# A change to a kernel

A Trainium2 kernel in Tile. Each change is traced through the code before it is run; then its result is given, and at the end why.

## The inputs

From the reference program:

~~~python
D_MODEL = 1024
BATCH = 1
SEQ = 1024
DEPTH = 1
HEAD_DIM = 64
N_Q_HEADS = 8
N_KV_HEADS = 2
Q_REP = N_Q_HEADS // N_KV_HEADS
ATTN_WIDTH = N_Q_HEADS * HEAD_DIM
KV_WIDTH = N_KV_HEADS * HEAD_DIM
WINDOW = 128
ATTN_BLOCK = 128
N_GMLP_GROUPS = 8
GMLP_WIDTH = D_MODEL - ATTN_WIDTH
GMLP_GROUP_DIM = GMLP_WIDTH // N_GMLP_GROUPS
CHUNK = 128
MIX_WIDTH = ATTN_WIDTH + GMLP_WIDTH
IN_WIDTH = ATTN_WIDTH + 2 * KV_WIDTH + 2 * GMLP_WIDTH
N_EXPERTS = 32
TOP_K = 4
D_FF = D_MODEL
SWIGLU_LIMIT = 7.0
SWIGLU_ALPHA = 1.702
MOE_BLOCK = 128
LN_EPS = 1e-5
DEEPNORM_ALPHA = (2.0 * DEPTH) ** 0.25
DEEPNORM_BETA = (8.0 * DEPTH) ** -0.25
NEG_INF = -1e30
kernel_name = "hybrid_swa_sink_gmlp_moe_deepnorm"
~~~

The reference program's inputs, by name, type and shape:

~~~text
x: float32 [1, 1024, 1024]
w_in: float32 [1, 1024, 1792]
b_in: float32 [1, 1792]
sinks: float32 [1, 8]
ln_v_g: float32 [1, 512]
ln_v_b: float32 [1, 512]
w_spatial: float32 [1, 8, 128, 128]
b_spatial: float32 [1, 8, 128]
w_out: float32 [1, 1024, 1024]
b_out: float32 [1, 1024]
ln1_g: float32 [1, 1024]
ln1_b: float32 [1, 1024]
w_router: float32 [1, 1024, 32]
b_router: float32 [1, 32]
w_gate: float32 [1, 32, 1024, 1024]
b_gate: float32 [1, 32, 1024]
w_up: float32 [1, 32, 1024, 1024]
b_up: float32 [1, 32, 1024]
w_down: float32 [1, 32, 1024, 1024]
b_down: float32 [1, 32, 1024]
ln2_g: float32 [1, 1024]
ln2_b: float32 [1, 1024]
~~~

## The kernel

This version passes the check below. Parts that the changes do not touch are left out, as marked.

~~~python
import math
from contextlib import ExitStack
import concourse.bass as bass
import concourse.tile as tile
from concourse import mybir
from concourse._compat import with_exitstack
F32 = mybir.dt.float32
F32R = mybir.dt.float32r
F16 = mybir.dt.float16
I32 = mybir.dt.int32
AF = mybir.ActivationFunctionType
OP = mybir.AluOpType
AX = mybir.AxisListType
PSUM = bass.MemoryType.PSUM
DRAM = bass.MemoryType.DRAM
S, D, NB = 1024, 1024, 8
ALPHA = 2.0 ** 0.25
EPS = 1e-5
NEG = -1e30
SENT = -3.0e38
BIG = 3.0e38
NE = 32
LIMIT = 7.0
HS, WS, ZS = 2.0 ** 4, 2.0 ** 10, 2.0 ** 8
G2S = 2.0 ** 11
CAP = [256, 244, 216, 204, 192, 186, 180, 172, 164, 160, 154, 150, 148, 144, 140, 136,
       132, 130, 126, 124, 120, 118, 114, 110, 106, 104, 102, 98, 96, 92, 88, 80]
ORDER = [r for i in range(NE // 2) for r in (i, NE - 1 - i)]
CAP = [CAP[r] for r in ORDER]
NFL = NE * 12
class Layer:
    def __init__(self, tc, ctx, a):
        self.tc, self.nc, self.a = tc, tc.nc, a
        self.base = ctx.enter_context(tc.tile_pool(name="base", bufs=1))
        self.dram = ctx.enter_context(tc.tile_pool(name="dram", bufs=1, space=DRAM))
    def consts(self):
        nc, p, a = self.nc, self.base, self.a
        self.iden = p.tile([128, 128], F32, name="iden")
        ones = p.tile([128, 128], F32, name="ones")
        nc.gpsimd.memset(ones, 1.0)
        nc.gpsimd.affine_select(self.iden, ones, pattern=[[-1, 128]], compare_op=OP.is_equal, fill=0.0,
                                base=0, channel_multiplier=1)
        self.amask = p.tile([128, 2, 128], F32, name="amask")
        nc.gpsimd.memset(self.amask, 0.0)
        nc.gpsimd.affine_select(self.amask[:, 0], self.amask[:, 0], pattern=[[1, 128]], compare_op=OP.is_gt,
                                fill=NEG, base=0, channel_multiplier=-1)
        nc.gpsimd.affine_select(self.amask[:, 1], self.amask[:, 1], pattern=[[-1, 128]], compare_op=OP.is_ge,
                                fill=NEG, base=0, channel_multiplier=1)
        self.i4 = p.tile([128, 32], F32, name="i4")
        nc.gpsimd.tensor_copy(self.i4, self.iden[:, 0:32])
        for g in range(1, 4):
            nc.gpsimd.tensor_add(self.i4, self.i4, self.iden[:, 32 * g:32 * g + 32])
        self.mhalf = p.tile([128, 8], F32, name="mhalf")
        nc.gpsimd.memset(self.mhalf, -0.5)
        self.iden16 = p.tile([128, 128], F16, name="iden16")
        nc.gpsimd.tensor_copy(self.iden16, self.iden)
        self.ones16 = p.tile([128, 128], F16, name="ones16")
        nc.gpsimd.memset(self.ones16, 1.0)
        self.below = p.tile([128, 128], F16, name="below")
        nc.gpsimd.affine_select(self.below, self.ones16, pattern=[[1, 128]], compare_op=OP.is_gt, fill=0.0,
                                base=0, channel_multiplier=-1)
        self.iota1 = p.tile([128, 256], F16, name="iota1")
        nc.gpsimd.iota(self.iota1, pattern=[[1, 256]], base=1, channel_multiplier=0,
                       allow_small_or_imprecise_dtypes=True)
        self.dummy = p.tile([128, 2], F32, name="dummy")
        nc.gpsimd.iota(self.dummy[:, 0:1], pattern=[[1, 1]], base=S, channel_multiplier=1,
                       allow_small_or_imprecise_dtypes=True)
        nc.gpsimd.tensor_scalar(self.dummy[:, 1:2], self.dummy[:, 0:1], -1.0, None, op0=OP.mult)
        self.tri = p.tile([96, 32], F32, name="tri")
        self.ibd = p.tile([96, 96], F32, name="ibd")
        nc.sync.dma_start(self.ibd, a["slots"])
        for g in range(3):
            gs = slice(32 * g, 32 * g + 32)
            nc.gpsimd.affine_select(self.tri[gs], ones[gs, 0:32], pattern=[[-1, 32]], compare_op=OP.is_gt,
                                    fill=0.0, base=0, channel_multiplier=1)
        self.ecol = p.tile([32, 1], F16, name="ecol")
        nc.gpsimd.iota(self.ecol, pattern=[[1, 1]], base=0, channel_multiplier=1,
                       allow_small_or_imprecise_dtypes=True)
        self.LG = p.tile([128, NB, 36], F32, name="LG")
        nc.gpsimd.memset(self.LG, SENT)
        self.T8 = p.tile([128, NB, 8], F32, name="T8")
        nc.gpsimd.memset(self.T8, SENT)
        self.M = p.tile([128, NB, NE], F16, name="M")
        self.cum = p.tile([128, NB + 1, NE], F16, name="cum")
        nc.gpsimd.memset(self.cum[:, 0], 0.0)
        self.TS = p.tile([96, NB, 128], F16, name="TS")
        self.FH = p.tile([128, NB], F32, name="FH")
        self.htab = self.dram.tile([S + 128, 2 * D], F16, name="htab")
        self.h32 = self.dram.tile([S + 128, D], F32, name="h32")
        self.acc = self.dram.tile([S + 128, D], F32, name="acc")
    def load_consts_a(self):
        nc, p, a = self.nc, self.keep, self.a
        self.bT = p.tile([128, 9], F32, name="bT")
        nc.gpsimd.dma_start(self.bT, a["b_t"])
        self.sink = p.tile([128, 8], F32, name="sink")
        nc.gpsimd.dma_start(self.sink, a["sink"].to_broadcast([128, 8]))
    def row(self, pool, name, n, eng=None):
        t = pool.tile([128, n], F32, name=name)
        (eng or self.nc.gpsimd).dma_start(t, self.a[name].to_broadcast([128, n]))
        return t
    def phase_a(self):
        tc, nc, a = self.tc, self.nc, self.a
        p = self.keep
        pa = self.pa
        ps = self.psa
        self.q = p.tile([128, 4, S], F32, name="q")
        self.kbd = p.tile([128, 2, S], F32, name="kbd")
        self.v = p.tile([128, NB, 128], F32, name="v")
        self.u = p.tile([128, 4, S], F32, name="u")
        self.g = p.tile([128, NB, 512], F32, name="g")
        nc.gpsimd.memset(self.kbd[0:64, 1], 0.0)
        nc.gpsimd.memset(self.kbd[64:128, 0], 0.0)
        zero = pa.tile([128, S], F32, name="zero")
        nc.gpsimd.memset(zero, 0.0)
        nc.gpsimd.dma_start(self.htab[S:], zero.bitcast(F16))
        nc.gpsimd.dma_start(self.h32[S:], zero)
        nc.gpsimd.dma_start(self.acc[S:], zero)
        xh, xl = {}, {}
        def load_x(h):
            xr = pa.tile([128, 8, 512], F32, name="raw", bufs=1)
            for k in range(0, 8, 2):
                nc.sync.dma_start(xr[:, k:k + 2], a["x_t"][h, :, k:k + 2])
            return xr
        def split_x(h, xr, k):
            t = pa.tile([128, 512], F32R, name="xh", bufs=10)
            nc.scalar.activation(t, xr[:, k], AF.Copy)
            xh[h, k] = t
            l = pa.tile([128, 512], F32R, name="xl", bufs=10)
            nc.vector.tensor_sub(l, xr[:, k], t.bitcast(F32))
            xl[h, k] = l
        def load_w(pc):
            kind, c0, n = pc
            if kind == "T":
                w = pa.tile([128, 8, 128 * n], F32, name="rw", bufs=2)
                for i in range(n):
                    nc.sync.dma_start(w[:, :, 128 * i:128 * i + 128], a["w_t"][c0 + i])
            else:
                w = pa.tile([128, 8, 320], F32, name="rw", bufs=2)
                nc.sync.dma_start(w, a["w_m"][c0])
            return w
        def split_w(pc, w):
            n = w.shape[2]
            wh = pa.tile([128, 8, n], F32R, name="wh", bufs=2)
            wl = pa.tile([128, 8, n], F32R, name="wl", bufs=2)
            for k in range(0, 8, 4):
                nc.scalar.activation(wh[:, k:k + 4], w[:, k:k + 4], AF.Copy)
                nc.vector.tensor_sub(wl[:, k:k + 4], w[:, k:k + 4], wh[:, k:k + 4].bitcast(F32))
            return wh, wl
        PIECES = [("T", 0, 2), ("T", 2, 2), ("T", 4, 1), ("M", 0, 0), ("M", 1, 0), ("T", 5, 2), ("T", 7, 2)]
        seq = [(h, pc) for h in range(2) for pc in PIECES]
        self.bvg = self.row(pa, "b_vg", 640)
        self.lvg = self.row(pa, "ln_vg", 512)
        self.lvb = self.row(pa, "ln_vb", 512)
        raw = {0: load_w(PIECES[0])}
        xr = {0: load_x(0)}
        raw[1] = load_w(PIECES[1])
        W = {0: split_w(PIECES[0], raw[0])}
        for k in range(8):
            split_x(0, xr[0], k)
        def t_chunk(h, pc, i, wh, wl):
            c = pc[1] + i
            pt = ps.tile([128, 512], F32, name="pt", bufs=4)
            cs = slice(128 * i, 128 * i + 128)
# ... lines 164 to 176 left out
        def m_block(h, pc, t, wh, wl):
            b = 4 * h + t
            pm = ps.tile([128, 512], F32, name="pt", bufs=4)
            ts = slice(128 * t, 128 * t + 128)
            for k in range(8):
                nc.tensor.matmul(pm[:, :320], xh[h, k][:, ts], wh[:, k], start=(k == 0), stop=False)
                nc.tensor.matmul(pm[:, :320], xl[h, k][:, ts], wh[:, k], start=False, stop=False)
                nc.tensor.matmul(pm[:, :320], xh[h, k][:, ts], wl[:, k], start=False, stop=(k == 7))
            if pc[1] == 0:
                nc.vector.tensor_add(self.v[:, b], pm[:, :128], self.bvg[:, :128])
                nc.vector.tensor_add(self.g[:, b, :192], pm[:, 128:320], self.bvg[:, 128:320])
            else:
                nc.vector.tensor_add(self.g[:, b, 192:], pm[:, :320], self.bvg[:, 320:])
                nc.scalar.activation(self.g[:, b], self.g[:, b], AF.Gelu_apprx_tanh)
                self.ln_v(b)
        for i, (h, pc) in enumerate(seq):
            if i + 1 < len(seq):
                if i + 1 == len(PIECES):
                    split_x(1, xr[1], 0)
                    split_x(1, xr[1], 1)
                W[i + 1] = split_w(seq[i + 1][1], raw.pop(i + 1))
            if i + 2 < len(seq):
                raw[i + 2] = load_w(seq[i + 2][1])
            if i == 1:
                xr[1] = load_x(1)
            wh, wl = W.pop(i)
            if pc[0] == "T":
                for j in range(pc[2]):
                    t_chunk(h, pc, j, wh, wl)
            else:
                for t in range(4):
                    m_block(h, pc, t, wh, wl)
            if i + 1 == len(PIECES):
                for k in range(2, 8):
                    split_x(1, xr[1], k)
    def ln_v(self, b):
        nc, pa = self.nc, self.pa
        g = self.g[:, b].rearrange("p (a d) -> p a d", d=64)
        st = pa.tile([128, 4, 8], F32, name="lnst", bufs=2)
        sq = pa.tile([128, 8, 64], F32, name="lnsq", bufs=2)
        def bc(x):
            return x[:, :, None].to_broadcast([128, 8, 64])
# ... lines 219 to 228 left out
    def phase_b(self):
        tc, nc, a = self.tc, self.nc, self.a
        pb, ps = self.pb, self.psb
        woh = pb.tile([128, 8, D], F32R, name="woh")
        wol = pb.tile([128, 8, D], F32R, name="wol")
        wsT = pb.tile([128, 8, 128], F32, name="wsT")
# ... lines 235 to 238 left out
        bs = pb.tile([128, 4, 128], F32, name="bs")
# ... lines 240 to 244 left out
        wr = pb.tile([128, 8, 32], F32, name="wr")
        nc.gpsimd.dma_start(wr, a["w_r"])
        def wo_piece(n):
            w = pb.tile([128, 8, 128], F32, name="t4k", bufs=3)
            nc.sync.dma_start(w, a["w_o"][n])
            return w
        def wo_split(n, w):
            cs = slice(128 * n, 128 * n + 128)
            nc.scalar.activation(woh[:, :, cs], w, AF.Copy)
            nc.vector.tensor_sub(wol[:, :, cs], w, woh[:, :, cs].bitcast(F32))
        P, ST, MX, XB, H = {}, {}, {}, {}, {}
        def load_xb(b):
            x = pb.tile([128, D], F32, name="xb", bufs=2)
            nc.sync.dma_start(x, a["x"][b])
            nc.scalar.mul(x, x, ALPHA)
            nc.gpsimd.tensor_add(x, x, bout)
            XB[b] = x
        PT, PO, PG, MH, HT, PL, TK = {}, {}, {}, {}, {}, {}, {}
        def scores(b):
# ... lines 264 to 267 left out
            s = P[b] = pb.tile([128, 4, 2, 256], F32, name="s", bufs=1)
            st = ST[b] = pb.tile([128, 5, 8], F32, name="st", bufs=2)
            for c in range(4):
                pp = ps.tile([128, 2, 256], F32, name="psc", bufs=2)
# ... lines 272 to 284 left out
        def weigh(b):
            nk = 256 if b else 128
            s, st = P[b], ST.pop(b)
            nc.vector.tensor_add(st[:, 4], st[:, 3], st[:, 2])
            nc.vector.reciprocal(st[:, 4], st[:, 4])
            for i in range(8):
                nc.vector.tensor_scalar(s[:, i // 2, i % 2, :nk], s[:, i // 2, i % 2, :nk], st[:, 4, i:i + 1], None,
                                        op0=OP.mult)
        def blocks(b):
            return [(0, b - 1), (1, b)] if b else [(0, b)]
        def turn(b):
            s = P.pop(b)
            for i, kb in blocks(b):
                for z in range(2):
                    pp = ps.tile([128, 4, 128], F32, name="pst", bufs=2)
                    for c in range(4):
                        nc.tensor.transpose(pp[:, c], s[:, c, z, 128 * i:128 * i + 128], self.iden)
                    t = PT[b, i, z] = pb.tile([128, 4, 128], F32, name="pT", bufs=4)
                    nc.scalar.copy(t, pp)
        def attend(b):
            mh, ml = MX[b]
            po = ps.tile([128, 4, 128], F32, name="pso", bufs=2)
            n = len(blocks(b))
            for i, kb in blocks(b):
                for z in range(2):
                    nc.tensor.matmul(po[64 * z:64 * z + 64], self.v[:, kb, 64 * z:64 * z + 64], PT.pop((b, i, z)),
                                     start=(i == 0), stop=(i == n - 1))
            nc.scalar.copy(mh[:, 0:4], po)
            nc.vector.tensor_sub(ml[:, 0:4], po, mh[:, 0:4].bitcast(F32))
        def gate(b):
            mh = pb.tile([128, 8, 128], F32R, name="mh", bufs=2)
            ml = pb.tile([128, 8, 128], F32R, name="ml", bufs=2)
            MX[b] = mh, ml
            pg = ps.tile([128, 4, 128], F32, name="pso", bufs=2)
# ... lines 319 to 323 left out
            sg = pb.tile([128, 4, 128], F32, name="sg", bufs=1)
# ... lines 325 to 328 left out
        def out_mm(b, n):
            mh, ml = MX[b]
            cs = slice(512 * n, 512 * n + 512)
            po = PO[b, n] = ps.tile([128, 512], F32, name="psp", bufs=2)
            for k in range(8):
                nc.tensor.matmul(po, mh[:, k], woh[:, k, cs], start=(k == 0), stop=False)
                nc.tensor.matmul(po, ml[:, k], woh[:, k, cs], start=False, stop=False)
                nc.tensor.matmul(po, mh[:, k], wol[:, k, cs], start=False, stop=(k == 7))
        def out_add(b, n):
            x = XB[b]
            cs = slice(512 * n, 512 * n + 512)
            nc.vector.tensor_add(x[:, cs], PO.pop((b, n)), x[:, cs])
            if n == 0:
                HT[b] = pb.tile([128, 2, 6], F32, name="bn", bufs=2), pb.tile([128, 4], F32, name="mv", bufs=2)
            nc.vector.bn_stats(HT[b][0][:, n], x[:, cs])
            if n:
                self.scale1(*HT[b])
        def norm1(b):
            x = XB[b]
            st, mv = HT.pop(b)
            self.scale2(mv)
            nc.scalar.activation(x, x, AF.Identity, scale=mv[:, 2:3], bias=mv[:, 3:4])
            nc.gpsimd.tensor_mul(x, x, l1g)
        def norm2(b):
            h = XB[b]
            nc.vector.tensor_add(h, h, l1b)
            hi = pb.tile([128, 2, D], F16, name="t4k", bufs=3)
# ... lines 356 to 361 left out
            ha = pb.tile([128, D], F32, name="t4k", bufs=3)
            nc.gpsimd.tensor_scalar(ha, h, ALPHA, None, op0=OP.mult)
            nc.sync.dma_start(self.acc[rows], ha)
        def route1(b):
            h = XB.pop(b)
            hT = H[b] = pb.tile([128, 8, 128], F32, name="t4k", bufs=3)
            for n in range(2):
                pp = ps.tile([128, 4, 128], F32, name="pst", bufs=2)
                for c in range(4):
                    k = 4 * n + c
                    nc.tensor.transpose(pp[:, c], h[:, 128 * k:128 * k + 128], self.iden)
                nc.scalar.copy(hT[:, 4 * n:4 * n + 4], pp)
        def route2(b):
            hT = H.pop(b)
            pl = ps.tile([128, 512], F32, name="psc", bufs=2)
            for k in range(8):
                gs = slice(32 * (k % 4), 32 * (k % 4) + 32)
                nc.tensor.matmul(pl[gs, :128], wr[:, k], hT[:, k], start=(k < 4), stop=(k >= 4),
                                 tile_position=(0, 32 * (k % 4)))
            lp = PL[b] = pb.tile([128, 128], F32, name="lp", bufs=1)
            nc.vector.tensor_copy(lp, pl[:, :128])
        def route3(b):
            p2 = ps.tile([128, 512], F32, name="psc", bufs=2)
# ... lines 385 to 387 left out
            t8 = pb.tile([128, 8], F32, name="t8", bufs=2)
            nc.vector.max(t8, lg)
            gt = pb.tile([128, 44], F32, name="gt", bufs=1)
# ... lines 391 to 394 left out
            mr = pb.tile([128, 36], F32, name="mr", bufs=2)
# ... lines 396 to 400 left out
        def route4(b):
            gt, mk = TK.pop(b), self.M[:, b]
            p3 = ps.tile([128, 512], F32, name="psc", bufs=2)
            nc.tensor.matmul(p3[:, :32], self.below, mk, start=True, stop=False)
            nc.tensor.matmul(p3[:, :32], self.ones16, self.cum[:, b], start=False, stop=True)
            nc.vector.reciprocal(gt[:, 34:35], gt[:, 33:34])
            nc.vector.scalar_tensor_tensor(gt[:, 0:32], gt[:, 0:32], gt[:, 34:35], mk, op0=OP.mult, op1=OP.mult)
            sk = TK[b] = pb.tile([128, 96], F16, name="sk", bufs=2)
            nc.vector.tensor_copy(sk[:, 32:64], gt[:, 0:32])
            nc.vector.tensor_sub(gt[:, 0:32], gt[:, 0:32], sk[:, 32:64])
            nc.vector.tensor_scalar(sk[:, 64:96], gt[:, 0:32], G2S, None, op0=OP.mult)
            nc.vector.scalar_tensor_tensor(sk[:, 0:32], p3[:, :32], 1.0, mk, op0=OP.add, op1=OP.mult)
        def route5(b):
            p4 = ps.tile([128, 1024], F16, name="psc", bufs=2)
            nc.tensor.transpose(p4[:96, :128], TK.pop(b), self.iden16)
            nc.vector.tensor_copy(self.TS[:, b], p4[:96, :128])
        w = [wo_piece(0), wo_piece(1)]
        load_xb(0)
        scores(0)
        for n in range(8):
            wo_split(n, w[n])
            if n + 2 < 8:
                w.append(wo_piece(n + 2))
        weigh(0)
        gate(0)
        turn(0)
        attend(0)
        load_xb(1)
        for b in range(NB + 2):
            def do(f, blk, *x):
                if 0 <= blk < NB:
                    f(blk, *x)
            do(scores, b + 1)
            do(norm1, b - 1)
            do(route2, b - 2)
            do(out_mm, b, 0)
            do(weigh, b + 1)
            do(out_add, b, 0)
            do(route3, b - 2)
            do(gate, b + 1)
            do(norm2, b - 1)
            do(out_mm, b, 1)
            do(turn, b + 1)
            do(route4, b - 2)
            do(out_add, b, 1)
            do(route1, b - 1)
            do(attend, b + 1)
            do(route5, b - 2)
            if b:
                do(load_xb, b + 1)
    def rank(self):
        nc, p, ps = self.nc, self.pm, self.psr
        self.V = p.tile([128, NB, NE, 4], F16, name="V")
        nc.gpsimd.memset(self.V[:, :, :, 1:2], 1.0)
        nc.gpsimd.iota(self.V[:, :, :, 0:1], pattern=[[128, NB], [0, NE], [0, 1]], base=0, channel_multiplier=1,
                       allow_small_or_imprecise_dtypes=True)
        self.PP = p.tile([128, NB, NE], F16, name="PP")
        w = p.tile([96, 8], F32, name="rkw")
        row = p.tile([128, NE], F32, name="crow")
        tot = p.tile([128, 3, NE], F16, name="tot")
        nc.vector.tensor_copy(tot, self.cum[:, NB:NB + 1].to_broadcast([128, 3, NE]))
        pr = ps.tile([128, 512], F32, name="pr", bufs=2)
        nc.tensor.matmul(pr[:, :NE], self.ones16, tot[:, 0], start=True, stop=True)
        nc.tensor.matmul(pr[:96, 64:65], tot.rearrange("p a e -> p (a e)"), self.ones16[:, 0:1], start=True, stop=True)
        nc.vector.tensor_copy(row, pr[:, :NE])
        nc.vector.tensor_copy(w[:, 0:1], pr[:96, 64:65])
        eq = p.tile([96, NE], F32, name="eq")
        nc.vector.scalar_tensor_tensor(eq, row[:96], w[:, 0:1], self.tri, op0=OP.is_equal, op1=OP.mult)
        nc.vector.scalar_tensor_tensor(eq, row[:96], w[:, 0:1], eq, op0=OP.is_gt, op1=OP.add,
                                       accum_out=w[:, 1:2])
        perm = p.tile([96, 96], F16, name="perm")
        nc.vector.tensor_scalar(perm, self.ibd, w[:, 1:2], None, op0=OP.is_equal)
        cnt = p.tile([32, 1], F16, name="cnt")
        nc.vector.tensor_copy(cnt, w[:32, 0:1])
        pe = ps.tile([128, 512], F32, name="pr", bufs=2)
        nc.tensor.matmul(pe[0:1, 0:32], self.ecol, perm[0:32, 0:32], start=True, stop=True)
        nc.tensor.matmul(pe[0:1, 32:64], cnt, perm[0:32, 0:32], start=True, stop=True)
        self.slot_e = p.tile([1, NE], I32, name="slot_e")
        nc.vector.tensor_copy(self.slot_e, pe[0:1, 0:32])
        self.slot_c = p.tile([1, NE], F32, name="slot_c")
        nc.vector.tensor_copy(self.slot_c, pe[0:1, 32:64])
        for g in range(2):
            pv = ps.tile([128, 4, 128], F32, name="pv", bufs=2)
            for i in range(4):
                nc.tensor.matmul(pv[:, i, :96], self.TS[:, 4 * g + i], perm, start=True, stop=True)
            nc.vector.tensor_copy(self.PP[:, 4 * g:4 * g + 4], pv[:, :, 0:32])
            for i in range(2):
                nc.vector.tensor_copy(self.V[:, 4 * g:4 * g + 4, :, 2 + i], pv[:, :, 32 + 32 * i:64 + 32 * i])
    def moe(self):
        tc, nc, a, pm, ps = self.tc, self.nc, self.a, self.pw, self.psm
        E, BI, IDX, GW, XG, XT, HID, YT = {}, {}, {}, {}, {}, {}, {}, {}
        def subs(j):
            n = CAP[j]
            return [(0, min(n, 128))] + ([(128, n - 128)] if n > 128 else [])
        def onehot(j):
            n = CAP[j]
            oh = OH[j] = pm.tile([128, NB, n], F16, name="oh", bufs=1)
            nc.vector.tensor_tensor(oh, self.iota1[:, None, :n].to_broadcast([128, NB, n]),
                                    self.PP[:, :, j:j + 1].to_broadcast([128, NB, n]), op=OP.is_equal)
        def rows_of(j):
            oh = OH.pop(j)
            pt = ps.tile([128, 512], F32, name="pt", bufs=2)
            for i, (o, m) in enumerate(subs(j)):
                p4 = PT[j, o] = pt[:, 4 * i:4 * i + 4]
                for b in range(NB):
                    nc.tensor.matmul(p4[:m], oh[:, b, o:o + m], self.V[:, b, j], start=(b == 0), stop=(b == NB - 1))
        def index(j):
            for o, m in subs(j):
                t = pm.tile([128, 4], F32, name="ixf", bufs=4)
                nc.vector.tensor_copy(t[:m], PT.pop((j, o))[:m])
                ix = IDX[j, o] = pm.tile([128, 1], I32, name="ix", bufs=10)
                nc.vector.scalar_tensor_tensor(t[:m, 0:1], t[:m, 1:2], self.dummy[:m, 1:2], t[:m, 0:1],
                                               op0=OP.mult, op1=OP.add)
                nc.vector.tensor_scalar(ix[:m], t[:m, 0:1], self.dummy[:m, 0:1], None, op0=OP.add)
                gw = GW[j, o] = pm.tile([128, 1], F32, name="gw", bufs=10)
                nc.vector.scalar_tensor_tensor(gw[:m], t[:m, 3:4], 1.0 / G2S, t[:m, 2:3], op0=OP.mult, op1=OP.add)
        def gather(j):
            for o, m in subs(j):
                x = XG[j, o] = pm.tile([128, 2 * D], F16, name="xg", bufs=4)
                nc.gpsimd.indirect_dma_start(out=x[:m], out_offset=None, in_=self.htab,
                                             in_offset=bass.IndirectOffsetOnAxis(ap=IDX[j, o][:m], axis=0))
        XP = {}
        def xpose(j, o, m):
            if o == 0:
                XT[j] = pm.tile([128, 2, 8, CAP[j]], F16, name="xt", bufs=2)
            x = XG.pop((j, o))
            for z in range(2):
                pt = XP[j, o, z] = ps.tile([128, 8, 128], F16, name="pt", bufs=2)
                for k in range(8):
                    nc.tensor.transpose(pt[:, k, :m], x[:m, z * D + 128 * k:z * D + 128 * k + 128],
                                        self.iden16[:m, :m])
        def xcopy(j, o, m):
            for z in range(2):
                nc.scalar.copy(XT[j][:, z, :, o:o + m], XP.pop((j, o, z))[:, :, :m])
        pieces, at = [], {}
        for s in range(NE + 1):
            if s == NE:
                pieces += [(None, 0, 0)] * 2
            for hf in range(2):
                for kind, j in (("g", s), ("u", s), ("d", s - 1)):
                    if 0 <= j < NE:
                        at[kind, j, hf] = len(pieces)
                        pieces.append((kind, j, hf))
        RAW, W, OH, PT, PG = {}, {}, {}, {}, {}
        nfl = [0]
        self.FL = self.pm.tile([128, NFL], F32, name="FL")
        def load(i):
            if not 0 <= i < len(pieces):
                return
            kind, j, hf = pieces[i]
            if kind is None:
                return
            if j not in E:
                E[j] = nc.sync.value_load(self.slot_e[0:1, j:j + 1], min_val=0, max_val=NE - 1)
                BI[j] = pm.tile([128, 24], F32, name="bi", bufs=3)
                nc.sync.dma_start(BI[j], a["b_e"][bass.ds(E[j], 1)].rearrange("o p c -> p (o c)"))
            src = a["w_" + kind][bass.ds(E[j], 1), hf].rearrange("o p k c -> p (o k) c")
            for z in range(2):
                w = RAW[i, z] = pm.tile([128, 4, 512], F32, name="raw", bufs=6)
                nc.sync.dma_start(w, src[:, 4 * z:4 * z + 4])
        def hi(i, z):
            if z == 0:
                W[i] = pm.tile([128, 2, 8, 512], F16, name="wsp", bufs=4)
            nc.scalar.activation(W[i][:, 0, 4 * z:4 * z + 4], RAW[i, z], AF.Copy, scale=WS)
        def lo(i, z):
            t = W[i][:, :, 4 * z:4 * z + 4]
            nc.vector.scalar_tensor_tensor(t[:, 1], RAW.pop((i, z)), WS, t[:, 0], op0=OP.mult, op1=OP.subtract,
                                           accum_out=self.FL[:, nfl[0]:nfl[0] + 1])
            nfl[0] += 1
        def mm(out, w, x, fc):
            n = 0
            for k in range(8):
                for wz, xz in ((0, 0), (0, 1), (1, 0)):
                    nc.tensor.matmul(out, w[:, wz, k, 128 * fc:128 * fc + 128], x[:, xz, k], start=(n == 0), stop=(n == 23))
                    n += 1
        def bc(t, c0, nf, n):
            return t[:, c0:c0 + nf, None].to_broadcast([128, nf, n])
        def groups(j):
            nf = 4 if CAP[j] <= 128 else 2
            return [(f, nf) for f in range(0, 4, nf)]
        def multiply(i):
            kind, j, hf = pieces[i]
            n = CAP[j]
            w = W.pop(i)
            x = (HID if kind == "d" else XT)[j]
            for f, nf in groups(j):
                pt = ps.tile([128, 512], F32, name="p" + kind, bufs=2)
                pt = PG[kind, j, hf, f] = pt[:, :nf * n].rearrange("p (f n) -> p f n", n=n)
                for q in range(nf):
                    mm(pt[:, q], w, x, f + q)
        GV, UV = {}, {}
        def glu1(j, hf, f, nf):
            n = CAP[j]
            c = 4 * hf + f
            if c == 0:
                HID[j] = pm.tile([128, 2, 8, n], F16, name="hid", bufs=2)
            pg, pu = PG.pop(("g", j, hf, f)), PG.pop(("u", j, hf, f))
            def tmp(nm):
                return pm.tile([128, 512], F32, name=nm, bufs=2)[:, :nf * n].rearrange("p (f n) -> p f n", n=n)
            gv, uv = GV[j, c], UV[j, c] = tmp("gv"), tmp("uv")
            nc.vector.scalar_tensor_tensor(gv, pg, 1.0 / (HS * WS), bc(BI[j], c, nf, n), op0=OP.mult, op1=OP.add)
            nc.vector.tensor_scalar(gv, gv, LIMIT, None, op0=OP.min)
            nc.vector.scalar_tensor_tensor(uv, pu, 1.0 / (HS * WS), bc(BI[j], 8 + c, nf, n), op0=OP.mult, op1=OP.add)
            nc.vector.tensor_scalar(uv, uv, LIMIT, -LIMIT, op0=OP.min, op1=OP.max)
        def glu2(j, c):
            nc.scalar.activation(GV[j, c], GV[j, c], AF.Gelu_apprx_sigmoid)
        def glu3(j, c):
            nc.vector.scalar_tensor_tensor(UV[j, c], UV[j, c], 1.0, GV[j, c], op0=OP.add, op1=OP.mult)
        def glu4(j, c, nf):
            nc.scalar.activation(HID[j][:, 0, c:c + nf], UV[j, c], AF.Copy, scale=ZS)
        def glu5(j, c, nf):
            h = HID[j][:, :, c:c + nf]
            nc.vector.scalar_tensor_tensor(h[:, 1], UV[j, c], ZS, h[:, 0], op0=OP.mult, op1=OP.subtract)
        def down(j, hf, f, nf):
            n = CAP[j]
            c = 4 * hf + f
            if c == 0:
                YT[j] = pm.tile([128, 8, n], F32, name="yt", bufs=1)
            nc.vector.scalar_tensor_tensor(YT[j][:, c:c + nf], PG.pop(("d", j, hf, f)), 1.0 / (ZS * WS),
                                           bc(BI[j], 16 + c, nf, n), op0=OP.mult, op1=OP.add)
        YP = {}
        def turn(j, o, m):
            for g in range(2):
                pt = YP[j, o, g] = ps.tile([128, 4, 128], F32, name="pt", bufs=2)
                for i in range(4):
                    nc.tensor.transpose(pt[:m, i], YT[j][:, 4 * g + i, o:o + m], self.iden)
        def combine(j, o, m):
            y = pm.tile([128, D], F32, name="y", bufs=2)
            for g in range(2):
                nc.scalar.activation(y[:m, 512 * g:512 * g + 512], YP.pop((j, o, g))[:m].rearrange("p a b -> p (a b)"),
                                     AF.Copy, scale=GW[j, o][:m])
            nc.gpsimd.indirect_dma_start(out=self.acc, out_offset=bass.IndirectOffsetOnAxis(ap=IDX[j, o][:m], axis=0),
                                         in_=y[:m], in_offset=None, compute_op=OP.add)
        LA, LD = 2, 4
        n = len(pieces)
        ev = {}
        for j in range(NE):
            t = at["g", j, 0]
            for k, (f, d) in enumerate(((onehot, 11), (rows_of, 10), (index, 9), (gather, 8))):
                ev.setdefault((max(t - d, -6 + k), f.__name__), []).append((f, (j,)))
            for q, (o, m) in enumerate(subs(j)):
                for f in (xpose, xcopy):
                    ev.setdefault((max(t - 3 + q, -2 + q), f.__name__), []).append((f, (j, o, m)))
                for f in (turn, combine):
                    ev.setdefault((at["d", j, 1] + 2 + q, f.__name__), []).append((f, (j, o, m)))
        def run(i, *names):
            for nm in names:
                for f, x in ev.pop((i, nm), []):
                    f(*x)
        for i in range(LD):
            load(i)
        for i in range(-6, n + 4):
            run(i, "index", "turn", "xpose")
            kind, j, hf = pieces[i - 1] if 0 < i <= n else (None, 0, 0)
            gr = groups(j)
            sp = [(i + LA, z) for z in range(2)] if 0 <= i + LA < n and pieces[i + LA][0] else []
            if kind == "u":
                for f, nf in gr:
                    glu1(j, hf, f, nf)
            if kind == "d":
                for f, nf in gr:
                    down(j, hf, f, nf)
            for x in sp:
                hi(*x)
            if kind == "u":
                for f, nf in gr:
                    glu2(j, 4 * hf + f)
            for x in sp[:1]:
                lo(*x)
            if kind == "u":
                for f, nf in gr:
                    glu3(j, 4 * hf + f)
                    glu4(j, 4 * hf + f, nf)
            for x in sp[1:]:
                lo(*x)
            if kind == "u":
                for f, nf in gr:
                    glu5(j, 4 * hf + f, nf)
            run(i, "combine", "xcopy", "onehot", "gather")
            if 0 <= i < n and pieces[i][0]:
                multiply(i)
            run(i, "rows_of")
            if i >= 0:
                load(i + LD)
        assert not ev
    def rescue(self):
        tc, nc, a, pm = self.tc, self.nc, self.a, self.pm
        with tc.tile_pool(name="psq", bufs=1, space=PSUM) as ps:
            bad = pm.tile([128, NFL + NB], F32, name="bad")
            nc.vector.tensor_scalar(bad[:, :NFL], self.FL, 0.0, 0.0, op0=OP.mult, op1=OP.not_equal)
            nc.vector.tensor_scalar(bad[:, NFL:], self.FH, 0.0, 0.0, op0=OP.mult, op1=OP.not_equal)
            bs = pm.tile([128, 1], F32, name="bads")
            nc.vector.tensor_reduce(bs, bad, axis=AX.X, op=OP.max)
            on = pm.tile([128, 128], F32, name="onesf")
            nc.vector.memset(on, 1.0)
            pt = ps.tile([128, 512], F32, name="pa", bufs=1)
            nc.tensor.matmul(pt[:, 0:1], on, bs, start=True, stop=True)
            ok = pm.tile([128, 1], F32, name="okf")
            nc.vector.tensor_scalar(ok, pt[:, 0:1], 0.5, None, op0=OP.is_lt)
            first = pm.tile([128, NE], F32, name="first")
            for j in range(NE):
                nc.vector.memset(first[:, j:j + 1], float(CAP[j]))
            nc.vector.tensor_scalar(first, first, ok, None, op0=OP.mult)
            rest = pm.tile([1, NE], F32, name="rest")
            nc.vector.tensor_sub(rest, self.slot_c, first[0:1])
            flag = pm.tile([1, 4], I32, name="flag")
            most = pm.tile([1, 2], F32, name="most")
            nc.vector.tensor_reduce(most[:, 0:1], rest, axis=AX.X, op=OP.max)
            nc.vector.tensor_scalar(flag[:, 0:1], most[:, 0:1], 0.0, None, op0=OP.max)
            nc.vector.tensor_scalar(flag[:, 1:2], ok[0:1], -1.0, 1.0, op0=OP.mult, op1=OP.add)
            nblk = pm.tile([1, NE], I32, name="nblk")
            nb = pm.tile([1, NE], F32, name="nblkf")
            step = pm.tile([1, NE], F32, name="step")
            nc.vector.memset(nb, 0.0)
            for k in range(NB):
                nc.vector.tensor_scalar(step, rest, 128.0 * k, None, op0=OP.is_gt)
                nc.vector.tensor_add(nb, nb, step)
            nc.vector.tensor_copy(nblk, nb)
            some = nc.values_load(flag[0:1, 0:1], min_val=0, max_val=S)
            allr = nc.values_load(flag[0:1, 1:2], min_val=0, max_val=1)
        with tc.If(some > 0):
            with tc.tile_pool(name="rq", bufs=1) as p, tc.tile_pool(name="psq2", bufs=1, space=PSUM) as ps:
                with tc.If(allr > 0):
                    for b in range(NB):
                        x = p.tile([128, D], F32, name="x", bufs=2)
                        nc.sync.dma_start(x, self.h32[128 * b:128 * b + 128])
                        nc.vector.tensor_scalar(x, x, ALPHA, None, op0=OP.mult)
                        nc.sync.dma_start(self.acc[128 * b:128 * b + 128], x)
                with tc.For_i(0, NE, 1) as j:
                    vj = p.tile([128, NB, 4], F16, name="vj")
                    nc.vector.tensor_copy(vj, self.V[:, :, bass.ds(j, 1)].rearrange("p b o c -> p b (o c)"))
                    pj = p.tile([128, NB], F32, name="pj")
                    nc.vector.tensor_copy(pj, self.PP[:, :, bass.ds(j, 1)].rearrange("p b o -> p (b o)"))
                    at = p.tile([128, 1], F32, name="at")
                    nc.vector.tensor_copy(at, first[:, bass.ds(j, 1)])
                    e = nc.sync.value_load(self.slot_e[0:1, bass.ds(j, 1)], min_val=0, max_val=NE - 1)
                    bi = p.tile([128, 24], F32, name="bi")
                    nc.sync.dma_start(bi, a["b_e"][bass.ds(e, 1)].rearrange("o p c -> p (o c)"))
                    nk = nc.values_load(nblk[0:1, bass.ds(j, 1)], min_val=0, max_val=NB)
                    with tc.For_i(0, nk, 1):
                        self.block(p, ps, vj, pj, at, e, bi)
    def block(self, p, ps, vj, pj, at, e, bi):
        nc, a = self.nc, self.a
        io = p.tile([128, 128], F32, name="io")
        nc.vector.tensor_scalar(io, self.iota1[:, :128], at, None, op0=OP.add)
        nc.vector.tensor_scalar(at, at, 128.0, None, op0=OP.add)
        oh = p.tile([128, NB, 128], F16, name="oh")
        for b in range(NB):
            nc.vector.tensor_scalar(oh[:, b], io, pj[:, b:b + 1], None, op0=OP.is_equal)
        pt = ps.tile([128, 512], F32, name="pa", bufs=1)
        for b in range(NB):
            nc.tensor.matmul(pt[:, :4], oh[:, b], vj[:, b], start=(b == 0), stop=(b == NB - 1))
        t = p.tile([128, 4], F32, name="t")
        nc.vector.tensor_copy(t, pt[:, :4])
        ix = p.tile([128, 1], I32, name="ix")
        nc.vector.scalar_tensor_tensor(t[:, 0:1], t[:, 1:2], self.dummy[:, 1:2], t[:, 0:1], op0=OP.mult, op1=OP.add)
        nc.vector.tensor_scalar(ix, t[:, 0:1], self.dummy[:, 0:1], None, op0=OP.add)
        gw = p.tile([128, 1], F32, name="gw")
        nc.vector.scalar_tensor_tensor(gw, t[:, 3:4], 1.0 / G2S, t[:, 2:3], op0=OP.mult, op1=OP.add)
        x = p.tile([128, D], F32, name="xr")
        nc.gpsimd.indirect_dma_start(out=x, out_offset=None, in_=self.h32,
                                     in_offset=bass.IndirectOffsetOnAxis(ap=ix, axis=0))
        def turn(src, name):
            dst = p.tile([128, NB, 128], F32, name=name)
            for g in range(2):
                pp = ps.tile([128, 4, 128], F32, name="pb", bufs=2)
                for i in range(4):
                    nc.tensor.transpose(pp[:, i], src(4 * g + i), self.iden)
                nc.vector.tensor_copy(dst[:, 4 * g:4 * g + 4], pp)
            return dst
        def product(kind, hf, rhs, name):
            w = p.tile([128, 8, 512], F32, name="w", bufs=2)
            nc.sync.dma_start(w, a["w_" + kind][bass.ds(e, 1), hf].rearrange("o p k c -> p (o k) c"))
            pp = ps.tile([128, 4, 128], F32, name=name, bufs=1)
            for f in range(4):
                for k in range(8):
                    nc.tensor.matmul(pp[:, f], w[:, k, 128 * f:128 * f + 128], rhs[:, k], start=(k == 0), stop=(k == 7))
            return pp
        def bc(c):
            return bi[:, c:c + 4, None].to_broadcast([128, 4, 128])
        xT = turn(lambda i: x[:, 128 * i:128 * i + 128], "xT")
        hid = p.tile([128, 8, 128], F32, name="hd")
        for hf in range(2):
            pg = product("g", hf, xT, "pg")
            pu = product("u", hf, xT, "pu")
            gv = p.tile([128, 4, 128], F32, name="gv")
            uv = p.tile([128, 4, 128], F32, name="uv")
# ... lines 788 to 791 left out
            nc.vector.tensor_scalar(uv, uv, LIMIT, -LIMIT, op0=OP.min, op1=OP.max)
            nc.vector.scalar_tensor_tensor(hid[:, 4 * hf:4 * hf + 4], uv, 1.0, gv, op0=OP.add, op1=OP.mult)
        yt = p.tile([128, 8, 128], F32, name="yt")
        for hf in range(2):
            py = product("d", hf, hid, "pg")
            nc.vector.tensor_add(yt[:, 4 * hf:4 * hf + 4], py, bc(16 + 4 * hf))
        y = turn(lambda i: yt[:, i], "yr")
        nc.vector.tensor_scalar(y, y, gw, None, op0=OP.mult)
        nc.gpsimd.indirect_dma_start(out=self.acc, out_offset=bass.IndirectOffsetOnAxis(ap=ix, axis=0),
                                     in_=y.rearrange("p a b -> p (a b)"), in_offset=None, compute_op=OP.add)
    def final(self):
        nc, a, p = self.nc, self.a, self.pf
        l2g = self.row(p, "ln2_g", D)
        l2b = self.row(p, "ln2_b", D)
        for b in range(NB):
            x = p.tile([128, D], F32, name="x", bufs=4)
            nc.sync.dma_start(x, self.acc[128 * b:128 * b + 128])
            self.norm(p, x, l2g, l2b)
            nc.scalar.dma_start(a["out"][128 * b:128 * b + 128], x)
    def scale1(self, st, mv):
        nc = self.nc
        nc.vector.bn_aggr(mv[:, 0:2], st)
        nc.vector.tensor_scalar(mv[:, 1:2], mv[:, 1:2], EPS, None, op0=OP.add)
        nc.gpsimd.tensor_tensor(mv[:, 2:3], mv[:, 1:2], self.mhalf[:, 0:1], op=OP.pow)
    def scale2(self, mv):
        self.nc.vector.tensor_scalar(mv[:, 3:4], mv[:, 0:1], mv[:, 2:3], -1.0, op0=OP.mult, op1=OP.mult)
    def norm(self, p, x, g, b):
        nc = self.nc
        st = p.tile([128, 2, 6], F32, name="bn", bufs=2)
        for n in range(2):
            nc.vector.bn_stats(st[:, n], x[:, 512 * n:512 * n + 512])
        mv = p.tile([128, 4], F32, name="mv", bufs=2)
        self.scale1(st, mv)
        self.scale2(mv)
        nc.scalar.activation(x, x, AF.Identity, scale=mv[:, 2:3], bias=mv[:, 3:4])
        nc.gpsimd.tensor_mul(x, x, g)
        nc.vector.tensor_add(x, x, b)
    def run(self):
        tc = self.tc
        with tc.manual_schedule():
            self.consts()
            with tc.tile_pool(name="keep", bufs=1) as self.keep:
                self.load_consts_a()
                with tc.tile_pool(name="pa", bufs=1) as self.pa, tc.tile_pool(name="psa", bufs=1, space=PSUM) as self.psa:
                    self.phase_a()
                with tc.tile_pool(name="pb", bufs=1) as self.pb, tc.tile_pool(name="psb", bufs=1, space=PSUM) as self.psb:
                    self.phase_b()
            with tc.tile_pool(name="pm", bufs=1) as self.pm:
                with tc.tile_pool(name="psr", bufs=1, space=PSUM) as self.psr:
                    self.rank()
                with tc.tile_pool(name="pw", bufs=1) as self.pw, tc.tile_pool(name="psm", bufs=1, space=PSUM) as self.psm:
                    self.moe()
                self.rescue()
            with tc.tile_pool(name="pf", bufs=1) as self.pf:
                self.final()
@with_exitstack
def hybrid_layer(ctx, tc, a):
    Layer(tc, ctx, a).run()
# ... lines 850 to 877 left out
    slots = np.full((3, 32, 3, NE), -1.0, np.float32)
# ... lines 879 to 883 left out
def kernel(**inputs):
    import numpy as np
    import concourse.bacc as bacc
    from concourse.bass_utils import run_bass_kernel_spmd
    arrays = lay(**{k: np.asarray(v) for k, v in inputs.items()})
    nc = bacc.Bacc("TRN2", target_bir_lowering=False, num_devices=1)
    aps = {n: nc.dram_tensor(n, x.shape, mybir.dt.from_np(x.dtype), kind="ExternalInput").ap() for n, x in arrays.items()}
    aps["out"] = nc.dram_tensor("out", (S, D), F32, kind="ExternalOutput").ap()
    with tile.TileContext(nc) as tc:
        hybrid_layer(tc, aps)
    r = run_bass_kernel_spmd(nc, [arrays], core_ids=[0])
    return r.results[0]["out"].reshape(1, S, D)
~~~

## The check

Each version is built for the chip and then run in the instruction-level simulator with its race detector on. The run must end, and the outputs must be finite and agree with the reference within bounds. A version can fail by a data race, a semaphore race, a deadlock, NaN or inf, wrong values, a read of memory that it has not written, or a refusal by the build. The simulator fills memory that was never written with NaN and refuses most reads of bytes that still belong to an earlier tile. Tile gives a tile its slot at its first write; tiles of one tag take their slots in the order in which the code first writes them, while other ready work may be reordered; a deadlock over slots is found when the kernel is built.

## Change 1, to the kernel above

~~~diff
--- before.py
+++ after.py
@@ -25,6 +25,7 @@
 G2S = 2.0 ** 11
 CAP = [256, 244, 216, 204, 192, 186, 180, 172, 164, 160, 154, 150, 148, 144, 140, 136,
        132, 130, 126, 124, 120, 118, 114, 110, 106, 104, 102, 98, 96, 92, 88, 80]
+XB, WB, RB, GB, LALD = 2, 3, 6, 4, (2, 4)
 ORDER = [r for i in range(NE // 2) for r in (i, NE - 1 - i)]
 CAP = [CAP[r] for r in ORDER]
 NFL = NE * 12
@@ -516,13 +517,13 @@
                 nc.vector.scalar_tensor_tensor(gw[:m], t[:m, 3:4], 1.0 / G2S, t[:m, 2:3], op0=OP.mult, op1=OP.add)
         def gather(j):
             for o, m in subs(j):
-                x = XG[j, o] = pm.tile([128, 2 * D], F16, name="xg", bufs=4)
+                x = XG[j, o] = pm.tile([128, 2 * D], F16, name="xg", bufs=GB)
                 nc.gpsimd.indirect_dma_start(out=x[:m], out_offset=None, in_=self.htab,
                                              in_offset=bass.IndirectOffsetOnAxis(ap=IDX[j, o][:m], axis=0))
         XP = {}
         def xpose(j, o, m):
             if o == 0:
-                XT[j] = pm.tile([128, 2, 8, CAP[j]], F16, name="xt", bufs=2)
+                XT[j] = pm.tile([128, 2, 8, CAP[j]], F16, name=f"xt{j % 2}", bufs=XB)
             x = XG.pop((j, o))
             for z in range(2):
                 pt = XP[j, o, z] = ps.tile([128, 8, 128], F16, name="pt", bufs=2)
@@ -533,14 +534,13 @@
             for z in range(2):
                 nc.scalar.copy(XT[j][:, z, :, o:o + m], XP.pop((j, o, z))[:, :, :m])
         pieces, at = [], {}
-        for s in range(NE + 1):
-            if s == NE:
-                pieces += [(None, 0, 0)] * 2
-            for hf in range(2):
-                for kind, j in (("g", s), ("u", s), ("d", s - 1)):
-                    if 0 <= j < NE:
-                        at[kind, j, hf] = len(pieces)
-                        pieces.append((kind, j, hf))
+        for s in range(0, NE + 2, 2):
+            prev = [("d", s - 2, 0), ("d", s - 2, 1), ("d", s - 1, 0), ("d", s - 1, 1)]
+            for t, (j, hf) in enumerate(((s, 0), (s + 1, 0), (s, 1), (s + 1, 1))):
+                for pc in (("g", j, hf), ("u", j, hf), prev[t]):
+                    if 0 <= pc[1] < NE:
+                        at[pc] = len(pieces)
+                        pieces.append(pc)
         RAW, W, OH, PT, PG = {}, {}, {}, {}, {}
         nfl = [0]
         self.FL = self.pm.tile([128, NFL], F32, name="FL")
@@ -552,15 +552,15 @@
                 return
             if j not in E:
                 E[j] = nc.sync.value_load(self.slot_e[0:1, j:j + 1], min_val=0, max_val=NE - 1)
-                BI[j] = pm.tile([128, 24], F32, name="bi", bufs=3)
+                BI[j] = pm.tile([128, 24], F32, name="bi", bufs=5)
                 nc.sync.dma_start(BI[j], a["b_e"][bass.ds(E[j], 1)].rearrange("o p c -> p (o c)"))
             src = a["w_" + kind][bass.ds(E[j], 1), hf].rearrange("o p k c -> p (o k) c")
             for z in range(2):
-                w = RAW[i, z] = pm.tile([128, 4, 512], F32, name="raw", bufs=6)
+                w = RAW[i, z] = pm.tile([128, 4, 512], F32, name="raw", bufs=RB)
                 nc.sync.dma_start(w, src[:, 4 * z:4 * z + 4])
         def hi(i, z):
             if z == 0:
-                W[i] = pm.tile([128, 2, 8, 512], F16, name="wsp", bufs=4)
+                W[i] = pm.tile([128, 2, 8, 512], F16, name="wsp", bufs=WB)
             nc.scalar.activation(W[i][:, 0, 4 * z:4 * z + 4], RAW[i, z], AF.Copy, scale=WS)
         def lo(i, z):
             t = W[i][:, :, 4 * z:4 * z + 4]
@@ -593,7 +593,7 @@
             n = CAP[j]
             c = 4 * hf + f
             if c == 0:
-                HID[j] = pm.tile([128, 2, 8, n], F16, name="hid", bufs=2)
+                HID[j] = pm.tile([128, 2, 8, n], F16, name=f"hid{j % 2}", bufs=2)
             pg, pu = PG.pop(("g", j, hf, f)), PG.pop(("u", j, hf, f))
             def tmp(nm):
                 return pm.tile([128, 512], F32, name=nm, bufs=2)[:, :nf * n].rearrange("p (f n) -> p f n", n=n)
@@ -631,7 +631,7 @@
                                      AF.Copy, scale=GW[j, o][:m])
             nc.gpsimd.indirect_dma_start(out=self.acc, out_offset=bass.IndirectOffsetOnAxis(ap=IDX[j, o][:m], axis=0),
                                          in_=y[:m], in_offset=None, compute_op=OP.add)
-        LA, LD = 2, 4
+        LA, LD = LALD
         n = len(pieces)
         ev = {}
         for j in range(NE):
~~~

### Trace

1. Hunks, in order.
 - New constants: XB=2, WB=3, RB=6, GB=4, LALD=(2, 4).
 - `xg` takes GB, still 4.
 - `xt` splits into tags `xt0`/`xt1`, 2 slots each.
 - The piece list is rebuilt by expert pairs, and the two `(None, 0, 0)` entries go.
 - `bi` goes from 3 to 5 slots; `raw` stays 6; `wsp` goes from 4 to 3.
 - `hid` splits into `hid0`/`hid1`, 2 slots each.
 - LA and LD keep 2 and 4. `yt` (1), `ix` and `gw` (10), `oh` (1) and the PSUM tags are untouched.

2. Piece order by hand. Block s=0 gives g(0,0) u(0,0) g(1,0) u(1,0) g(0,1) u(0,1) g(1,1) u(1,1), indices 0 to 7. Each later block s starts at B = 8+12(s/2-1), with offsets g(s,0) 0, u 1, d(s-2,0) 2, g(s+1,0) 3, u 4, d(s-2,1) 5, g(s,1) 6, u 7, d(s-1,0) 8, g(s+1,1) 9, u 10, d(s-1,1) 11. Block 30 starts at 176. Block 32 holds only d(30,0)=188, d(30,1)=189, d(31,0)=190, d(31,1)=191. There are 192 pieces, so 384 `lo` calls fill NFL=384 columns exactly. Every FL column is written.

3. Space. The odd experts have ranks 31 to 16, so at most 132: an `xt1` or `hid1` slot is 2·8·132·2 = 4224 bytes. The split adds 2·8448, `bi` adds 192, and `wsp` gives back 16384, so the net growth is 704 bytes.
 Summing `pw`: oh 4096, ixf/ix/gw 768, xg 16384, xt 24832, raw 49152, wsp 49152, bi 480, hid 24832, gv+uv 8192, yt 8192, y 8192 = 194272. With about 8640 for base and 7904 for `pm`, this is about 210816, against roughly 208 KiB = 212992 that the Trainium skill's SBUF page gives as usable. It fits by about 2 KiB.

4. Is `wsp` with 3 slots enough? At iteration i, `hi` writes W[i+2], and the slot is that of W[i-1], read by `multiply(i-1)` in the previous iteration. W[i] and W[i+1] hold the other two. Closed.

5. `raw`: the steady `load(i+4)` takes the slots of piece i+1, last read by `lo` in iteration i-1. The preload writes 8 tiles into 6 slots, so the sync queue waits for `lo(0)`; nothing before that `lo` needs a later sync load. No cycle.

6. `bi`: BI[s] loads at B-4, and its slot is that of BI[s-5], finished at the end of block s-4. BI[s+1] loads at B-1 and replaces BI[s-4], finished by B-6. Five suffice.

7. `xt` and `hid`: XT[s+2] is first written at offset 9 of block s and replaces XT[s-2], last read a block before. HID[s+2] replaces HID[s-2], whose d pieces at offsets 2 and 5 of block s do overlap the start of glu for s, but s+2 comes a block later. Both close on `bufs=2` per parity.

8. `oh`: `onehot(0)` and `onehot(1)` both fall at -6, with one slot. The second waits for `rows_of(0)` on the tensor queue, which needs only `onehot(0)`. No cycle.

9. Does `ix`, with 10 slots, still cover an expert's life, now that it is longer? `index(j)` runs at t-9 and `combine(j, o)` at at["d",j,1]+2+q. Tiles per expert near the end: 26 (CAP 144) two, 27 (126) one, 28 (140) two, 29 (130) two, 30 (136) two, 31 (132) two. From IDX[26,0] to IDX[31,128] that is 11 tiles. The eleventh reuses the slot of IDX[26,0].

10. Times: g(31,0)=179, so `index(31)` is at 170, first in that iteration by `run(i, "index", "turn", "xpose")`. d(26,1) is at 164+5=169, so `down(26, 1, ...)` is in iteration 170, after `index` on the same Vector queue; `turn(26,0)` and `combine(26,0)` are at 171.
 So the Vector write of `ix[:m]` for (31,128) waits for the scatter of `combine(26,0)`, which needs `y` from `turn`, which needs YT[26], which needs `down(26,1)` behind the waiting write. `gw` has the same count, with its reader also in `combine`. In code order this is a closed cycle. The Trainium skill's tensor and PSUM pages describe the Vector queue as strict FIFO, so the chip would not step past the wait.

11. `yt`, one slot, middle blocks: `down(s-1,0)` opens YT at offset 9, after `turn(s-2)` at 7 and 8; `down(s,0)` opens at the next offset 3, after turns at 1 and 2. These close.

12. `yt` at the tail, with the None entries gone. `turn(30,0)` is at 191 and `turn(30,128)` at 192, since CAP[30]=136 gives two subs. `down(31,0)` is at 191 and first writes YT[31], which needs YT[30] released, that is, `turn(30,128)`. Between them on the tensor queue stands `multiply(191)` for d(31,1): CAP[31]=132 gives two groups, hence two `pd` banks of 2, both held by d(31,0) until `down(31,0)` reads them.
 The chain is: `down(31,0)` waits for `turn(30,128)`, which is behind `multiply(191)`, which waits for `down(31,0)`. A second cycle. Previously the two blanks put `down(31,0)` one iteration after the last turn of 30.

13. Could reordering open them? The code runs under `tc.manual_schedule()`, which points to each engine keeping code order. A scheduler free to hoist `down(26,1)` before the index write, and `turn(30,128)` before the matmuls, would escape; the printed lines ask for no such hoist.

14. `xg`: gather(s) at B-8 and xpose at B-3, B-2; gather(s+1) at B-5, xpose from B. Four slots suffice. For `pt`, `turn` and `xpose` sharing an iteration leave the tensor queue waiting on `combine`, which needs only earlier work.

15. Weighing: reads, shapes, banks and space hold. Two slot cycles remain, the `ix`/`gw` one at iteration 170 and the `yt`/`pd` one at 191, both independent of data and certain in code order. The forecast is that the build reports a deadlock over slots, the `ix` one being met first.

Verdict before the run: it deadlocks (chance of passing: 6 in 100).

### Result

The version deadlocked.

~~~text
DeadlockException: Deadlock detected!
Tile ix_25259 (needed by I-25261, InstTensorScalarPtr from kernel.py::515) is waiting for a slot of tag 'ix' (without tag= or offset=, a tile's tag is its name) of pool 'pw' (bufs=10); all of that tag's slots are held by ix_21741, ix_21748, ix_22107, ix_23284, ix_23291, ix_23658, ix_23665, ix_24866, ix_24873, ix_25252.
Tile raw_25500 (needed by I-25501, InstDMACopy from kernel.py::560) is waiting for a slot of tag 'raw' (without tag= or offset=, a tile's tag is its name) of pool 'pw' (bufs=6); all of that tag's slots are held by raw_25101, raw_25103, raw_25246, raw_25248, raw_25369, raw_25371.
If the tiles on a line above must be live at the same time, raise bufs= for their tag or give some of them another tag.
  line 892, in kernel: with tile.TileContext(nc) as tc:
~~~

## Trying a fix

Steps 9 and 10 hold: ix_25259 is the second tile of expert 31, eleventh against `bufs=10`; raw_25500 likely queues behind it. Six experts can overlap, so `ix` and `gw` need 12. Step 12's `yt` cycle also needs blanks, as does `down(30,0)` right behind d(29,1).

~~~diff
--- before.py
+++ after.py
@@ -510,9 +510,9 @@
                 t = pm.tile([128, 4], F32, name="ixf", bufs=4)
                 nc.vector.tensor_copy(t[:m], PT.pop((j, o))[:m])
-                ix = IDX[j, o] = pm.tile([128, 1], I32, name="ix", bufs=10)
+                ix = IDX[j, o] = pm.tile([128, 1], I32, name="ix", bufs=12)
                 nc.vector.scalar_tensor_tensor(t[:m, 0:1], t[:m, 1:2], self.dummy[:m, 1:2], t[:m, 0:1],
                                                op0=OP.mult, op1=OP.add)
                 nc.vector.tensor_scalar(ix[:m], t[:m, 0:1], self.dummy[:m, 0:1], None, op0=OP.add)
-                gw = GW[j, o] = pm.tile([128, 1], F32, name="gw", bufs=10)
+                gw = GW[j, o] = pm.tile([128, 1], F32, name="gw", bufs=12)
                 nc.vector.scalar_tensor_tensor(gw[:m], t[:m, 3:4], 1.0 / G2S, t[:m, 2:3], op0=OP.mult, op1=OP.add)
         def gather(j):
@@ -538,4 +538,6 @@
             prev = [("d", s - 2, 0), ("d", s - 2, 1), ("d", s - 1, 0), ("d", s - 1, 1)]
             for t, (j, hf) in enumerate(((s, 0), (s + 1, 0), (s, 1), (s + 1, 1))):
+                if s == NE and t % 2 == 0:
+                    pieces += [(None, 0, 0)] * 2
                 for pc in (("g", j, hf), ("u", j, hf), prev[t]):
                     if 0 <= pc[1] < NE:
~~~

Twelve slots hold two tiles for each of six overlapping experts. With blanks at 188, 189, 192 and 193, `down(30,0)` comes at 191 after the turns at 189 and 190, and `down(31,0)` at 195 after those at 193 and 194. The real pieces and the 384 `FL` columns are unchanged. The added slots cost about 128 bytes of roughly 2 KiB spare; the space total and an unseen queue cycle remain the risks. Chance of passing: 86 in 100.

The patched version passed the check.

The run confirms that the build orders the patched version and that its values agree; it was not run on a chip. The patch cures the fault, giving up the change's removal of the blank pieces, with four put back. "`ix` and `gw` need 12" is false: the printed capacities put 11 live at most. One blank in each gap would also part the last turn from the next `down` in code order. The blanks were not tested alone.

## Why change 1 failed

The deciding rule, from the message and the check, is that a tile takes a slot at its first write and waits while all of its tag's slots are held; the wait never ends if the release itself depends on the waiting write, here because `down(26, 1, ...)`, which the releasing scatter needs, stands behind that write on the Vector queue. In the base order an expert's life was shorter, about four experts or 8 tiles, so ten slots sufficed.

On a chip. The build stops while the instructions are being ordered, so no program exists and nothing reaches a chip.

The trace in hindsight. Steps 9 and 10 decided it; iteration 170, which the message does not name, recounts from the code.

Step 15, "Two slot cycles remain", is false: code order gives three. Without a blank, d(30,0) is piece 188, so `down(30,0)` at 189 opens the single `yt` slot before `turn(29,128)` at 190, which sits behind `multiply(189)` waiting for `pd`. Step 11 covered only middle blocks.

The cycle of step 12 recounts correctly, but the message does not report it; no run shows either tail cycle. The patched version has neither: its blanks put each of the two `down` calls one iteration after the last turn of the expert before. The result settles step 13's doubt for `ix`.

To carry over. When a piece order is changed so that an expert stays live longer, count the tiles of each small tag between first write and last reader at the worst run of capacities, here the last six experts. Recheck the tail separately, where missing pieces shorten the distance between a one-slot tile's last reader and its next writer.
